# A change to a kernel

A Trainium2 kernel in Tile. Each change is traced through the code before it is run; then its result is given, and at the end why.

## The inputs

From the reference program:

~~~python
D_MODEL = 1024
BATCH = 1
SEQ = 256
DEPTH = 2
CTX_LEN = 256
GRID_W = 64
HEAD_DIM = 64
ROPE_THETA = 10000.0
EPS = 1e-6
Q_BLOCK = 128
N_BRANCH = 4
BRANCH_WIDTH = 256
A_HEADS = 4
A_KV_HEADS = 2
B_HEADS = 4
B_Q_RANK = 256
B_KV_RANK = 128
B_NOPE = 64
B_ROPE = 32
B_V = 64
C_HEADS = 4
C_KV_HEADS = 2
WINDOW = 128
WIN_BLOCK = 128
POOL_WINDOWS = (2, 4, 8, 16)
POOL_GROUPS = 4
POOL_DIM = 64
D_FF = ((8 * D_MODEL + 3 * 256 - 1) // (3 * 256)) * 256
IN_SPLITS = (A_HEADS * HEAD_DIM, A_KV_HEADS * HEAD_DIM, A_KV_HEADS * HEAD_DIM,
             B_Q_RANK, B_KV_RANK, B_ROPE,
             C_HEADS * HEAD_DIM, C_KV_HEADS * HEAD_DIM, C_KV_HEADS * HEAD_DIM,
             POOL_GROUPS * POOL_DIM, N_BRANCH * D_MODEL)
D_IN = sum(IN_SPLITS)
kernel_name = 'hybrid_prefix_diffusion_block'
_drawn_inputs = setup_inputs
def setup_inputs(seed: int = 0) -> dict:
    key = jax.random.key(seed)
    ks = iter(jax.random.split(key, 32))
    f32 = jnp.float32
    L = DEPTH
    def nrm(shape, fan_in):
        return jax.random.normal(next(ks), shape, f32) * fan_in ** -0.5
    def gain(shape, noise=0.02):
        return 1.0 + noise * jax.random.normal(next(ks), shape, f32)
    return {
        'x': jax.random.normal(next(ks), (BATCH, SEQ, D_MODEL), f32),
        'c': jax.random.normal(next(ks), (BATCH, D_MODEL), f32),
        'ctx': jax.random.normal(next(ks), (BATCH, CTX_LEN, D_MODEL), f32),
        'c_ctx': jax.random.normal(next(ks), (D_MODEL,), f32),
        'ada_w': nrm((L, D_MODEL, 6 * D_MODEL), D_MODEL),
        'ada_b': 0.02 * jax.random.normal(next(ks), (L, 6 * D_MODEL), f32),
        'mix_pre_g': gain((L, D_MODEL)),
        'mix_post_g': gain((L, D_MODEL)),
        'ffn_pre_g': gain((L, D_MODEL)),
        'ffn_post_g': gain((L, D_MODEL)),
        'w_in': nrm((L, D_MODEL, D_IN), D_MODEL),
        'a_qn_g': gain((L, HEAD_DIM)),
        'a_kn_g': gain((L, HEAD_DIM)),
        'b_qa_g': gain((L, B_Q_RANK)),
        'b_kva_g': gain((L, B_KV_RANK)),
        'b_w_qb': nrm((L, B_Q_RANK, B_HEADS * (B_NOPE + B_ROPE)), B_Q_RANK),
        'b_w_kvb': nrm((L, B_KV_RANK, B_HEADS * (B_NOPE + B_V)), B_KV_RANK),
        'c_sink': jax.random.normal(next(ks), (L, C_HEADS), f32),
        'd_w_pool': nrm((L, POOL_GROUPS, POOL_DIM, POOL_DIM), POOL_DIM),
        'd_scale': gain((L, POOL_GROUPS * POOL_DIM), 0.1),
        'w_branch': nrm((L, N_BRANCH, BRANCH_WIDTH, D_MODEL), BRANCH_WIDTH),
        'w_out': nrm((L, D_MODEL, D_MODEL), D_MODEL),
        'w_ffn1': nrm((L, D_MODEL, D_FF), D_MODEL),
        'w_ffn3': nrm((L, D_MODEL, D_FF), D_MODEL),
        'w_ffn2': nrm((L, D_FF, D_MODEL), D_FF),
    }
def setup_inputs(seed=0):
    import zlib
    import numpy as np
    out = dict(_drawn_inputs(seed))
    spreads = {}
    factors = {'mix_pre_g': 3.89,
     'mix_post_g': 3.946,
     'ffn_pre_g': 3.545,
     'ffn_post_g': 4.506,
     'a_qn_g': 8.0,
     'a_kn_g': 8.0,
     'b_qa_g': 8.0,
     'b_kva_g': 8.0,
     'c_sink': 8.0}
    for name, (base, spread) in spreads.items():
        noise = np.random.default_rng([zlib.crc32(name.encode()), seed]).standard_normal(out[name].shape)
        drawn = base * np.exp(spread * noise) if base else spread * noise
        out[name] = jnp.asarray(drawn.astype(out[name].dtype))
    for name, factor in factors.items():
        out[name] = (out[name] * factor).astype(out[name].dtype)
    return out
~~~

## The kernel

This version passes the check below.

~~~python
from contextlib import ExitStack
import numpy as np
import concourse.bass as bass
import concourse.tile as tile
from concourse import mybir
F = mybir.dt.float32
R = mybir.dt.float32r
BF = mybir.dt.bfloat16
AF = mybir.ActivationFunctionType
ALU = mybir.AluOpType
AX = mybir.AxisListType
D = 1024
NK = 8
LAYERS = 2
D_FF = 2816
NF = D_FF // 128
C_QA, C_KA, C_QBA, C_KVBA, C_QC, C_KC, C_U, C_G = 0, 256, 512, 768, 928, 1184, 1440, 1696
EPS = 1e-6
WB = 7
RB = 3
TB = 2
AB = 3
ZT = 2
PN = 0
OF = 2
FB = 28
GB = 4
PB = 2
FILL = (2.3, 1.5)
RATE = (1.3, 0.5, 1.0, 0.7)
CUT = (3, 6)
XPOS = (1, 0)
PUMP = ((0, 20, 5, 5, 20, 5), (10, 0, 2.5, 0, 7.5, 0))
NEG = -1e30
def shape_tables():
    t = np.arange(256)
    row, col = (t // 64).astype(np.float32), (t % 64).astype(np.float32)
    def rope(rot):
        n = rot // 4
        inv = np.float32(10000.0) ** (-np.arange(n, dtype=np.float32) / np.float32(n))
        ang = np.concatenate([row[:, None] * inv, col[:, None] * inv], axis=-1).astype(np.float32)
        c, s = np.cos(ang).astype(np.float32), np.sin(ang).astype(np.float32)
        return np.concatenate([c, c, -s, s], axis=-1)
    def tok(a):
        return np.ascontiguousarray(a.reshape(2, 128, -1).transpose(1, 0, 2))
    r64, r32 = tok(rope(64)), tok(rope(32))
    pool = np.zeros((4, 256, 256), np.float32)
    for g, w in enumerate((2, 4, 8, 16)):
        for i in range(256):
            a, b = max(i - w // 2, 0), min(i + w - w // 2, 256)
            pool[g, a:b, i] = np.float32(1) / np.float32(b - a)
            pool[g, i, i] -= 1
    pool = np.ascontiguousarray(pool.reshape(4, 2, 128, 256).transpose(2, 0, 1, 3))
    i = np.arange(128)
    mask = np.zeros((128, 2, 128), np.float32)
    mask[:, 0][i[None, :] > i[:, None]] = NEG
    mask[:, 1][i[None, :] < i[:, None]] = NEG
    return {"rope64": r64, "rope32": r32, "pool": pool, "mask": mask, "ident": np.eye(128, dtype=np.float32)}
class Backbone:
    def __init__(self, tc, ctx, d):
        self.tc, self.nc, self.d = tc, tc.nc, d
        p = lambda name, bufs=1, **k: ctx.enter_context(tc.tile_pool(name=name, bufs=bufs, **k))
        self.const = p("const")
        self.wp = p("w")
        self.hp = p("h")
        self.mp = p("m")
        self.ap_ = p("ada")
        self.small = p("small", 5)
        self.psg = p("psg", 4, space=bass.MemoryType.PSUM)
        self.psa = p("psa", 4, space=bass.MemoryType.PSUM)
    def act(self, out, in_, func=AF.Copy, **k):
        return self.nc.scalar.activation(out, in_, func, **k)
    def tt(self, out, a, b, op):
        return self.nc.vector.tensor_tensor(out=out, in0=a, in1=b, op=op)
    def ts(self, out, a, s1, s2=None, op0=ALU.mult, op1=ALU.add):
        if s2 is None:
            return self.nc.vector.tensor_scalar(out=out, in0=a, scalar1=s1, scalar2=None, op0=op0)
        return self.nc.vector.tensor_scalar(out=out, in0=a, scalar1=s1, scalar2=s2, op0=op0, op1=op1)
    def stt(self, out, a, s, b, op0, op1):
        return self.nc.vector.scalar_tensor_tensor(out=out, in0=a, scalar=s, in1=b, op0=op0, op1=op1)
    def split(self, h, l, src, scale=None):
        if scale is None:
            self.act(h, src)
            self.tt(l, src, h.bitcast(F), ALU.subtract)
        else:
            self.act(h, src, scale=scale)
            self.stt(l, src, scale, h.bitcast(F), ALU.mult, ALU.subtract)
    def sm(self, n, tag):
        return self.small.tile([128, n], F, tag=tag, name=tag)
    def pow_half(self, v, n, tag):
        r = self.sm(n, "r" + tag)
        self.nc.gpsimd.tensor_tensor(out=r, in0=v, in1=self.mhalf[:, 0:n], op=ALU.pow)
        return r
    def rstd(self, ss, n, n_el, tag):
        v = self.sm(n, "v" + tag)
        self.ts(v, ss, 1.0 / n_el, EPS)
        return self.pow_half(v, n, tag)
    def wload(self, src, nk, n):
        raw = self.wp.tile([128, 1024], F, tag="raw", name="raw", bufs=RB)
        rv = raw[:, 0:nk * n].rearrange("p (k n) -> p k n", k=nk)
        self.nc.sync.dma_start(rv, src)
        out, step = [], 512 // n
        for k0 in range(0, nk, step):
            m = min(step, nk - k0)
            h, l = (self.wp.tile([128, 512], R, tag=x, name=x, bufs=WB) for x in ("wh", "wl"))
            self.split(h[:, 0:m * n], l[:, 0:m * n], rv[:, k0:k0 + m].rearrange("p k n -> p (k n)"))
            out += [(h[:, i * n:(i + 1) * n], l[:, i * n:(i + 1) * n]) for i in range(m)]
            self.tick()
        return out
    def tick(self):
        self.due += self.rate
        while self.due >= 1:
            self.due -= 1
            next(self.bg, None)
    def background(self, g, rate):
        self.bg, self.rate, self.due = g, rate, 0.0
    def wunit(self, w, c0, n, k0=0, nk=NK):
        v = w.rearrange("(k p) n -> p k n", p=128)
        out = []
        step = 1024 // n
        for k in range(k0, k0 + nk, step):
            m = min(step, k0 + nk - k)
            out += self.wload(v[:, k:k + m, c0:c0 + n], m, n)
        return out
    def gemm(self, jobs, nk):
        for k in range(nk):
            for ps, lhs, rhs, opens in jobs:
                (ah, al), (bh, bl) = lhs[k], rhs[k]
                mm, last = self.nc.tensor.matmul, k == nk - 1
                mm(ps, ah, bh, start=k == 0 and opens, stop=False, skip_group_check=True)
                mm(ps, ah, bl, start=False, stop=False, skip_group_check=True)
                mm(ps, al, bh, start=False, stop=last, skip_group_check=True)
    def gemm1(self, ps, lhs, rhs):
        self.gemm([(ps, lhs, rhs, True)], len(lhs))
    def tr(self, out, in_):
        k = in_.shape[0]
        self.nc.tensor.transpose(out, in_, self.ident[0:k, 0:k])
    def pg(self):
        return self.psg.tile([128, 512], F, tag="g", name="g")
    def pa(self):
        return self.psa.tile([128, 512], F, tag="a", name="a")
    def setup(self):
        nc, d, c = self.nc, self.d, self.const
        t = lambda shape, name, dt=F: c.tile(shape, dt, name=name, tag=name)
        self.ident = t([128, 128], "ident")
        cin = self.tp.tile([16, 128], F, tag="cin", name="cin")
        nc.sync.dma_start(cin[0:8], d["c"].rearrange("o (k p) -> (o k) p", p=128))
        nc.scalar.dma_start(cin[8:16], d["c_ctx"].rearrange("(k p) -> k p", p=128))
        nc.sync.dma_start(self.ident, d["ident"])
        self.quads = t([128, 32], "quads")
        ones = self.tp.tile([128, 128], F, tag="ones", name="ones")
        nc.vector.memset(ones, 1.0)
        self.onesr = t([128, 128], "onesr", R)
        self.act(self.onesr, ones)
        self.mhalf = t([128, 8], "mhalf")
        nc.vector.memset(self.mhalf, -0.5)
        ps = self.pa()
        self.tr(ps[:, 0:16], cin)
        th, u = t([128, 16], "silu_t"), t([128, 16], "silu_u")
        self.cs = t([128, 2, 8], "cs")
        self.act(th, ps[:, 0:16], AF.Tanh, scale=0.5)
        self.stt(u, th, 1.0, ps[:, 0:16], ALU.add, ALU.mult)
        self.ts(self.cs.rearrange("p a b -> p (a b)"), u, 0.5)
        nc.vector.reduce_sum(self.quads, self.ident.rearrange("p (q c) -> p c q", q=4), axis=AX.X)
    def vectors(self, l):
        d, c, g = self.d, self.const, self.nc.sync.dma_start
        vin = self.tp.tile([85, 128], F, tag=f"vin{l}", name="vin")
        row = lambda a: a[l].rearrange("(k p) -> k p", p=128)
        at = 0
        for name in ("mix_pre_g", "ffn_pre_g", "ada_b", "d_scale", "b_qa_g", "b_kva_g", "mix_post_g", "ffn_post_g"):
            r = row(d[name])
            g(vin[at:at + r.shape[0]], r)
            at += r.shape[0]
        yield
        ps = self.pa()
        self.tr(ps[:, 0:85], vin)
        col = c.tile([128, 85], F, tag=f"cols{l}", name="cols")
        self.act(col, ps[:, 0:85])
        self.cols[l] = dict(mix=col[:, 0:8], ffn=col[:, 8:16], ada=col[:, 16:64], ds=col[:, 64:66],
                            qa=col[:, 66:68], kva=col[:, 68:69], mixp=col[:, 69:77], ffnp=col[:, 77:85])
        yield
    def tables(self):
        nc, d, c, g = self.nc, self.d, self.const, self.nc.sync.dma_start
        t = lambda shape, name, dt=F: c.tile(shape, dt, name=name, tag=name)
        self.r64, self.r32 = t([128, 2, 128], "r64"), t([128, 2, 64], "r32")
        g(self.r64, d["rope64"])
        g(self.r32, d["rope32"])
        mf = self.tp.tile([128, 2, 128], F, tag="mf", name="mf")
        g(mf, d["mask"])
        self.mask, self.identb = t([128, 2, 128], "mask", BF), t([128, 128], "identb", BF)
        nc.vector.tensor_copy(self.mask, mf)
        nc.vector.tensor_copy(self.identb, self.ident)
    def layer_consts(self, l):
        nc, d, c = self.nc, self.d, self.const
        t = lambda shape, name, dt=F: c.tile(shape, dt, name=name, tag=name)
        g = nc.gpsimd.dma_start
        gk = t([128, 2, 64], "gk")
        g(gk[:, 0], d["a_qn_g"][l].partition_broadcast(128))
        g(gk[:, 1], d["a_kn_g"][l].partition_broadcast(128))
        self.gk = gk
        self.rg = t([128, 2, 2, 128], "rg")
        for tt in range(2):
            self.tt(self.rg[:, tt, :, 0:64], gk, self.r64[:, tt:tt + 1, 0:64].to_broadcast([128, 2, 64]), ALU.mult)
            for a, b in ((0, 32), (32, 0)):
                self.tt(self.rg[:, tt, :, 64 + a:96 + a], gk[:, :, b:b + 32],
                        self.r64[:, tt:tt + 1, 64 + a:96 + a].to_broadcast([128, 2, 32]), ALU.mult)
        self.sink, self.nsink = t([128, 4], "sink"), t([128, 4], "nsink")
        g(self.sink, d["c_sink"][l].partition_broadcast(128))
        self.ts(self.nsink, self.sink, -1.0)
        wpl = t([128, 2, 128], "wpl")
        nc.vector.memset(wpl, 0.0)
        for i in range(4):
            o = 64 * (i % 2)
            g(wpl[o:o + 64, i // 2, o:o + 64], d["d_w_pool"][l, i])
        self.wpl = wpl
    def ada_first(self, load, vec):
        w = self.d["ada_w"][0].rearrange("(k p) n -> p k n", p=128)
        raw = {}
        for h in range(2):
            for k in range(0, NK, 2):
                for j in range(2):
                    t = self.tp.tile([128, 2, 512], F, tag="ada", name="ada", bufs=16)
                    self.nc.sync.dma_start(t, w[:, k:k + 2, j * D + h * 512:j * D + h * 512 + 512])
                    raw[j, h, k], raw[j, h, k + 1] = t[:, 0], t[:, 1]
                if h == 0 and k == 2:
                    next(vec)
                if (h, k) == XPOS:
                    load()
        for j in range(2):
            for s in range(2):
                self.mod[0, j, s] = self.const.tile([128, NK], F, tag=f"ada0{j}{s}", name="adac")
        def add(j, h, x, y):
            c = slice(4 * h, 4 * h + 4)
            for s in range(2):
                o = self.mod[0, j, s][:, c]
                self.tt(o, x[:, :, s], o if y is None else y[:, c], ALU.add)
        v = self.vsums()
        for h in range(2):
            cut = (CUT[h], 0)
            ps = [self.pg() for j in range(2)]
            acc = [self.ap_.tile([128, 512], F, tag="acc", name="acc", bufs=2) for s in range(2)]
            for k in range(NK):
                for j in range(2):
                    if k >= cut[j]:
                        self.nc.tensor.matmul(ps[j][0:2], self.cs[:, :, k], raw[j, h, k], start=k == cut[j], stop=k == NK - 1)
                    else:
                        for s in range(2):
                            self.ada_step(acc[s], raw[j, h, k], s, k, self.ts)
            if h == 0:
                next(vec)
            for s in range(2):
                self.quad_sums(v[:, s, 16 * h:16 * h + 16], acc[s])
            pv = self.pg()
            self.fold_quads(pv, v[:, :, 16 * h:16 * h + 16])
            add(0, h, pv[:, 0:8].rearrange("p (s k) -> p k s", s=2), self.cols[0]["ada"])
            for j in range(2):
                row = self.tp.tile([128, 512], F, tag="row", name="row", bufs=4)
                self.act(row[0:2], ps[j][0:2])
                x = pv[:, 8 + 8 * j:16 + 8 * j].rearrange("p (k s) -> p k s", s=2)
                for k in range(4):
                    self.tr(x[:, k], row[0:2, k * 128:(k + 1) * 128])
                add(j, h, x, self.cols[0]["ada"][:, NK:2 * NK] if j else None)
            yield
    def vsums(self):
        return self.small.tile([128, 2, 32], F, tag="vsum", name="vsum", bufs=2)
    def ada_step(self, acc, raw, s, k, first):
        if k == 0:
            first(acc, raw, self.cs[:, s, 0:1])
        else:
            self.stt(acc, raw, self.cs[:, s, k:k + 1], acc, ALU.mult, ALU.add)
    def quad_sums(self, v, acc):
        tr = self.ap_.tile([128, 512], F, tag="araw", name="atr", bufs=AB)
        self.nc.vector.transpose(tr, acc)
        self.nc.vector.reduce_sum(v, tr.rearrange("p (a b) -> p a b", b=32), axis=AX.X)
    def fold_quads(self, ps, v):
        n = v.shape[1] * v.shape[2] // 4
        for i in range(4):
            self.nc.tensor.matmul(ps[32 * i:32 * i + 32, 0:n], self.quads,
                                  v.rearrange("p s (k i) -> p i s k", i=4)[:, i], start=True, stop=True)
    def ada_cols(self, l, j, streams):
        out = {s: self.const.tile([128, NK], F, tag=f"ada{l}{j}{s}", name="adac") for s in streams}
        self.mod.update({(l, j, s): out[s] for s in streams})
        w = self.d["ada_w"][l].rearrange("(k p) n -> p k n", p=128)
        v = self.vsums()
        for h in range(2):
            c = slice(j * D + h * 512, j * D + h * 512 + 512)
            acc = {s: self.ap_.tile([128, 512], F, tag="acc", name="acc", bufs=2) for s in streams}
            for k in range(NK):
                raw = self.ap_.tile([128, 512], F, tag="araw", name="araw", bufs=AB)
                self.nc.sync.dma_start(raw, w[:, k, c])
                for s in streams:
                    self.ada_step(acc[s], raw, s, k, lambda o, x, c: self.act(o, x, scale=c))
                if k < NK - 1:
                    yield
            for s in streams:
                self.quad_sums(v[:, s, 16 * h:16 * h + 16], acc[s])
            yield
        ps = self.pa()
        self.fold_quads(ps, v[:, streams[0]:streams[-1] + 1])
        for i, s in enumerate(streams):
            self.tt(out[s], ps[:, 8 * i:8 * i + 8], self.cols[l]["ada"][:, j * NK:j * NK + 8], ALU.add)
    def ab(self, l, which, s, cs=(slice(0, NK),)):
        o = {"mix": 0, "ffn": 3}[which]
        sc = self.mod[l, o + 1, s]
        for c in cs:
            self.stt(sc[:, c], sc[:, c], 1.0, self.cols[l][which][:, c], ALU.add, ALU.mult)
        return sc, self.mod[l, o, s]
    def gate_rows(self, l, which, streams):
        out = {}
        j, post = {"mix": (2, "mixp"), "ffn": (5, "ffnp")}[which]
        for s in streams:
            g = out[s] = self.tp.tile([128, D], F, tag="G", name="G", bufs=2)
            col = self.mod[l, j, s]
            self.tt(col, col, self.cols[l][post], ALU.mult)
            parts = [self.small.tile([128, NK], dt, tag="gc" + n, name="gc" + n) for dt, n in ((R, "h"), (R, "l"))]
            self.split(parts[0], parts[1], col)
            for h in range(2):
                ps = self.pa()
                for i, p in enumerate(parts):
                    dg = self.wp.tile([128, 512], R, tag="wl" if i else "wh", name="dg", bufs=WB)
                    for k in range(4):
                        self.ts(dg[:, k * 128:(k + 1) * 128], self.ident, p[:, 4 * h + k:4 * h + k + 1].bitcast(F))
                    self.nc.tensor.matmul(ps, self.onesr, dg, start=i == 0, stop=i == 1)
                self.act(g[:, h * 512:h * 512 + 512], ps)
        return out
    def normed(self, x, ss, out):
        v = self.sm(1, "vn")
        self.ts(v, ss[:, 0:1], ss[:, 1:2], EPS, ALU.add, ALU.add)
        r = self.pow_half(v, 1, "n")
        for h in range(2):
            c = slice(h * 512, h * 512 + 512)
            self.ts(out[:, c], x[:, c], r)
    def turn_in(self, t, x, pss, ks):
        for k in ks:
            if k not in pss:
                pss[k] = self.pa()
            for i in range(2):
                o = i * 256 + t * 128
                self.tr(pss[k][:, o:o + 128], x[:, (k + i) * 128:(k + i + 1) * 128])
    def modulated(self, s, pss, ab, h):
        a, b = ab
        c = slice(s * 256, s * 256 + 256)
        for k, ps in pss.items():
            for i in range(2):
                t = self.ap_.tile([128, 256], F, tag="araw", name="hm", bufs=AB)
                src = ps[:, i * 256:(i + 1) * 256]
                sc, bi = a[:, k + i:k + i + 1], b[:, k + i:k + i + 1]
                if i:
                    self.ts(t, src, sc, bi)
                else:
                    self.act(t, src, AF.Identity, scale=sc, bias=bi)
                self.split(h[k + i][0][:, c], h[k + i][1][:, c], t)
    def squares(self, x, junk, tag="ssn"):
        ss = self.sm(2, tag)
        for h in range(2):
            c = slice(h * 512, h * 512 + 512)
            self.act(junk[:, c], x[:, c], AF.Square, scale=1 / 32, accum_out=ss[:, h:h + 1])
        return ss
    def postnorm(self, u, ssp, x, square=True):
        v = self.sm(1, "vp")
        self.nc.vector.reduce_sum(v, ssp, axis=AX.X)
        self.ts(v, v, EPS, op0=ALU.add)
        r = self.pow_half(v, 1, "p")
        ss = self.sm(2, "ssn")
        for h in range(2):
            c = slice(h * 512, h * 512 + 512)
            self.stt(x[:, c], u[:, c], r, x[:, c], ALU.mult, ALU.add)
            if square:
                self.act(u[:, c], x[:, c], AF.Square, scale=1 / 32, accum_out=ss[:, h:h + 1])
        return ss
    def h_tiles(self, name):
        return [tuple(self.hp.tile([128, 512], R, tag="h", name=name, bufs=16) for _ in range(2)) for _ in range(NK)]
    def cols_of(self, h, c):
        return [(a[:, c], b[:, c]) for a, b in h]
    def tok(self, s, t):
        return slice(s * 256 + t * 128, s * 256 + t * 128 + 128)
    def group(self):
        return self.qp.tile([128, 5, 512], R, tag="grp", name="grp", bufs=GB)
    def tok_gemm(self, h, w, n, order, nk):
        out = {}
        for grp in order:
            jobs = []
            for s in grp:
                ps = self.pg()
                for t in range(2):
                    out[s, t] = ps[:, 256 * t:256 * t + n]
                    jobs.append((out[s, t], self.cols_of(h, self.tok(s, t)), w, t == 0))
            self.gemm(jobs, nk)
        return out
    def last_gemm(self, h, w, nk, s, evac, norm):
        for t in range(2):
            ps = self.pg()[:, 0:256]
            self.gemm([(ps, self.cols_of(h, self.tok(s, t)), w, True)], nk)
            evac(3, {(s, t): ps})
            norm(t)
    def z_unit(self, l, c0, n, hs, streams):
        w = self.wunit(self.d["w_in"][l], c0, n)
        return self.tok_gemm(hs, w, n, [streams], NK).items()
    def put_v(self, grps, s, t, ps):
        o = (2 * s + t) * 128
        for g, grp in enumerate(grps):
            v = grp[:, 4, o:o + 128]
            self.split(v[:, 0:64], v[:, 64:128], ps[:, g])
    def z_gqa(self, l, kind, cq, hs, qs):
        zq = {(s, t): self.qp.tile([128, 6, 64], F, tag="zq", name="zq", bufs=4) for s in (0, 1) for t in range(2)}
        for (s, t), ps in self.z_unit(l, cq, 256, hs, qs):
            self.act(zq[s, t][:, 0:4].rearrange("p a b -> p (a b)"), ps)
        yield 5.2 * len(qs)
        grps = [self.group() for _ in range(2)]
        for (s, t), ps in self.z_unit(l, cq + 256, 256, hs, (0, 1)):
            z = zq[s, t]
            self.act(z[:, 4:6].rearrange("p a b -> p (a b)"), ps[:, 0:128])
            self.put_v(grps, s, t, ps[:, 128:256].rearrange("p (g d) -> p g d", g=2))
            h0 = 0 if s in qs else 4
            zz = z[:, h0:6]
            n = 6 - h0
            if kind == "A":
                sq = self.qp.tile([128, 6, 64], F, tag="zt", name="zsq", bufs=ZT)
                self.tt(sq[:, 0:n], zz, zz, ALU.mult)
                ss = self.sm(8, "ssq")
                self.nc.vector.reduce_sum(ss[:, 0:n], sq[:, 0:n], axis=AX.X)
                r = self.rstd(ss[:, 0:n], n, 64, "q")
                self.tt(zz, zz, r.unsqueeze(2).to_broadcast([128, n, 64]), ALU.mult)
                if s == 1:
                    for a, b, j in ((h0, 4, 0), (4, 6, 1)):
                        if b > a:
                            self.tt(z[:, a:b], z[:, a:b], self.gk[:, j:j + 1].to_broadcast([128, b - a, 64]), ALU.mult)
            if s == 0:
                parts = ((0, 4, self.rg[:, t, 0:1]), (4, 6, self.rg[:, t, 1:2])) if kind == "A" else ((0, 6, self.r64[:, t:t + 1]),)
                self.rope(z, parts, 64)
        yield 10.4
        self.zq, self.grps = zq, grps
    def qk_gqa(self, qs):
        zq, grps = self.zq, self.grps
        pss = {}
        for b in (2, 0, 1):
            ps = self.pa()
            for s in (qs if b < 2 else (0, 1)):
                for t in range(2):
                    self.tr(ps[:, self.tok(s, t)], zq[s, t][:, 2 * b:2 * b + 2].rearrange("p a b -> p (a b)"))
            if b == 2:
                for g in range(2):
                    k = ps[64 * g:64 * g + 64]
                    self.split(grps[g][0:64, 2], grps[g][0:64, 3], k)
                    self.act(grps[g][64:128, 2], k)
            else:
                n = 256 * len(qs)
                grp, q0, q1 = grps[b], ps[0:64, 0:n], ps[64:128, 0:n]
                for a, q in enumerate((q0, q1)):
                    self.split(grp[0:64, a, 0:n], grp[64:128, a, 0:n], q)
        return grps
    def rope(self, z, parts, n):
        h = n // 2
        t2 = self.qp.tile([128, 6, 64], F, tag="zt", name="zt", bufs=ZT)
        for a, b, tab in parts:
            w = b - a
            bc = lambda x, m: x.to_broadcast([128, w, m])
            self.tt(t2[:, a:b, 0:h], z[:, a:b, h:n], bc(tab[:, :, n:n + h], h), ALU.mult)
            self.tt(t2[:, a:b, h:n], z[:, a:b, 0:h], bc(tab[:, :, n + h:2 * n], h), ALU.mult)
            self.tt(z[:, a:b, 0:n], z[:, a:b, 0:n], bc(tab[:, :, 0:n], n), ALU.mult)
        a, b = parts[0][0], parts[-1][1]
        self.tt(z[:, a:b, 0:n], z[:, a:b, 0:n], t2[:, a:b, 0:n], ALU.add)
    def scores(self, kind, grp, a, qc, kc):
        if kind == "B":
            q = lambda i: grp[0:96, i, qc]
            k = lambda i: grp[0:96, 2 + i, kc]
            return [(q(0), k(0)), (q(0), k(1)), (q(1), k(0))]
        return [(grp[:, a, qc], grp[:, 2, kc]), (grp[0:64, a, qc], grp[0:64, 3, kc])]
    def soft(self, kind, grp, a, head, s, qt):
        nc = self.nc
        scale = 96 ** -0.5 if kind == "B" else 0.125
        kc = slice(256, 512) if s else slice(0, 512)
        nk = kc.stop - kc.start
        ps = self.pa()
        mms = self.scores(kind, grp, a, self.tok(s, qt), kc)
        masked = kind == "C" and s == 0
        for i, (x, y) in enumerate(mms):
            nc.tensor.matmul(ps[:, 0:nk], x, y, start=i == 0, stop=i == len(mms) - 1 and not masked)
        if masked:
            m0 = 128 - 128 * qt
            nc.tensor.matmul(ps[:, m0:m0 + 128], self.identb, self.mask[:, qt], start=False, stop=True)
        nm = self.sm(1, "nm")
        nc.vector.reduce_max(nm, ps[:, 0:nk], axis=AX.X)
        if kind == "C":
            self.ts(nm, nm, -scale, self.nsink[:, head:head + 1], ALU.mult, ALU.min)
        else:
            self.ts(nm, nm, -scale)
        p = self.qp.tile([128, 512], F, tag="p", name="p", bufs=PB)[:, 0:nk]
        sm = self.sm(1, "sume")
        self.act(p, ps[:, 0:nk], AF.Exp, scale=scale, bias=nm, accum_out=sm)
        if kind == "C":
            e = self.sm(1, "esink")
            self.act(e, self.sink[:, head:head + 1], AF.Exp, bias=nm)
            self.tt(sm, sm, e, ALU.add)
        ri = self.sm(1, "rinv")
        nc.vector.reciprocal(ri, sm)
        if (2 * head + qt) % 4 < PN:
            self.act(p, p, scale=ri)
        else:
            self.ts(p, p, ri)
        return p
    def attend(self, kind, heads, ot, streams):
        nc = self.nc
        units = [(i, s, qt) for s in streams for i in range(len(heads)) for qt in range(2)]
        f = {}
        def turn(u, p):
            i, s, qt = u
            nkt = p.shape[1] // 128
            if qt == 0:
                self.pt = [self.qp.tile([128, 4, 256], R, tag=n, name=n, bufs=2) for n in ("pth", "ptl")]
            ps = self.pa()
            for k in range(nkt):
                self.tr(ps[:, k * 128:(k + 1) * 128], p[:, k * 128:(k + 1) * 128])
            w = slice(qt * 128, qt * 128 + 128)
            self.split(self.pt[0][:, 0:nkt, w], self.pt[1][:, 0:nkt, w], ps[:, 0:nkt * 128].rearrange("p (k q) -> p k q", q=128))
            return self.pt
        def values(u, pt):
            i, s, qt = u
            grp, a, head = heads[i]
            kts = (2, 3) if s else (0, 1, 2, 3)
            po = self.pa()
            n = len(kts)
            for j in range(2):
                for k in range(n):
                    nc.tensor.matmul(po[:, 0:256], grp[:, 4, kts[k] * 128:kts[k] * 128 + 128], pt[j][:, k],
                                     start=j == 0 and k == 0, stop=j == 1 and k == n - 1)
            e = head % 2
            if e == 0:
                f[s] = self.qp.tile([128, 256], F, tag="of", name="of", bufs=OF)
            r = slice(64 * e, 64 * e + 64)
            self.act(f[s][r], po[64:128, 0:256])
            self.tt(f[s][r], po[0:64, 0:256], f[s][r], ALU.add)
            if e == 1:
                c = slice(s * 256, s * 256 + 256)
                self.split(ot[0][:, head // 2, c], ot[1][:, head // 2, c], f[s])
        ps = {}
        late = None
        for j in range(len(units) + 1):
            if j < len(units):
                i, s, qt = units[j]
                grp, a, head = heads[i]
                ps[j] = self.soft(kind, grp, a, head, s, qt)
            if late:
                values(*late)
                late = None
            if j:
                u = units[j - 1]
                pt = turn(u, ps.pop(j - 1))
                if u[2] == 1:
                    late = (u, pt)
                yield FILL[u[1]]
        values(*late)
    def o_tiles(self):
        return [self.qp.tile([128, 2, 512], R, tag="o", name="o", bufs=4) for _ in range(2)]
    def z_mla(self, l, hs, qs):
        nc = self.nc
        both = (0, 1)
        cols = self.cols[l]
        bw = self.group().rearrange("p a b -> p (a b)")
        wq = [bw[:, 768 * i:768 * i + 768].rearrange("p (k n) -> p k n", k=2) for i in range(2)]
        wk = [bw[:, 1536 + 512 * i:2048 + 512 * i] for i in range(2)]
        raw = self.wp.tile([128, 1024], F, tag="raw", name="raw", bufs=RB)
        vq = raw[:, 0:768].rearrange("p (k n) -> p k n", k=2)
        nc.sync.dma_start(vq, self.d["b_w_qb"][l].rearrange("(k p) n -> p k n", p=128))
        for k in range(2):
            x = vq[:, k].rearrange("p (h e) -> p h e", h=4)
            for (a, b), (o, n) in (((0, 64), (0, 256)), ((64, 96), (256, 128))):
                y = [w[:, k, o:o + n].rearrange("p (h e) -> p h e", h=4) for w in wq]
                self.split(y[0], y[1], x[:, :, a:b])
        raw = self.wp.tile([128, 1024], F, tag="raw", name="raw", bufs=RB)
        nc.sync.dma_start(raw[:, 0:512], self.d["b_w_kvb"][l])
        x = raw[:, 0:512].rearrange("p (h e) -> p h e", h=4)
        for i in range(2):
            y = [w[:, 256 * i:256 * i + 256].rearrange("p (h e) -> p h e", h=4) for w in wk]
            self.split(y[0], y[1], x[:, :, 64 * i:64 * i + 64])
        qT4 = self.group()
        kvl = self.qp.tile([128, 512], R, tag="kvl", name="kvl")
        qT = [(qT4[:, 0], qT4[:, 1]), (qT4[:, 2], qT4[:, 3]), (qT4[:, 4], kvl)]
        def latent(ps, n, s, t, slot):
            sq = self.qp.tile([128, 256], F, tag="zt", name="lsq", bufs=ZT)
            ss = self.sm(1, "ssl")
            self.act(sq[:, 0:n], ps[:, 0:n], AF.Square, accum_out=ss)
            r = self.rstd(ss, 1, n, "l")
            y = self.ap_.tile([128, 512], F, tag="acc", name="zl", bufs=2)
            self.act(y[:, 0:n], ps[:, 0:n], scale=r)
            pt = self.pa()
            for k in range(n // 128):
                self.tr(pt[:, k * 128:(k + 1) * 128], y[:, k * 128:(k + 1) * 128])
            c = self.tok(s, t)
            for k in range(n // 128):
                g = cols["qa"][:, k:k + 1] if n == 256 else cols["kva"]
                self.split(qT[slot + k][0][:, c], qT[slot + k][1][:, c], pt[:, k * 128:(k + 1) * 128], scale=g)
        w = self.wunit(self.d["w_in"][l], C_QBA, 416)
        part = lambda s: w if s in qs else self.cols_of(w, slice(256, 416))
        pss = {(s, t): self.pg() for s in both for t in range(2)}
        self.gemm([(pss[s, t][:, 0 if s in qs else 256:416], self.cols_of(hs, self.tok(s, t)), part(s), True)
                   for s, t in pss], NK)
        zr = {}
        for (s, t), ps in pss.items():
            latent(ps[:, 256:384], 128, s, t, 2)
            if s in qs:
                latent(ps, 256, s, t, 0)
            z = zr[s, t] = self.qp.tile([128, 5, 32], F, tag="zr", name="zr", bufs=4)
            self.act(z[:, 4], ps[:, 384:416])
        lat = lambda slot, c: (qT[slot][0][:, c], qT[slot][1][:, c])
        for s in both:
            for t in range(2):
                z = zr[s, t]
                if s in qs:
                    ps = self.pg()
                    self.gemm1(ps[:, 0:128], [lat(k, self.tok(s, t)) for k in range(2)],
                               [(wq[0][:, k, 256:384], wq[1][:, k, 256:384]) for k in range(2)])
                    self.act(z[:, 0:4].rearrange("p a b -> p (a b)"), ps[:, 0:128])
                if s == 0:
                    self.rope(z, ((0, 5, self.r32[:, t:t + 1]),), 32)
        self.mla = wq, wk, lat, zr
    def qk_mla(self, pair, qs):
        wq, wk, lat, zr = self.mla
        grps = [self.group() for _ in range(2)]
        m = slice(pair * 128, pair * 128 + 128)
        n = 256 * len(qs)
        pq, pk = self.pa(), self.pa()
        self.gemm1(pq[:, 0:n], [(wq[0][:, k, m], wq[1][:, k, m]) for k in range(2)], [lat(k, slice(0, n)) for k in range(2)])
        for e in range(2):
            self.split(grps[e][0:64, 0, 0:n], grps[e][0:64, 1, 0:n], pq[64 * e:64 * e + 64, 0:n])
        self.gemm1(pk, [(wk[0][:, m], wk[1][:, m])], [lat(2, slice(0, 512))])
        for e in range(2):
            self.split(grps[e][0:64, 2], grps[e][0:64, 3], pk[64 * e:64 * e + 64])
        pq, pk = self.pa(), self.pa()
        for s in (0, 1):
            for t in range(2):
                if s in qs:
                    self.tr(pq[0:64, self.tok(s, t)], zr[s, t][:, 2 * pair:2 * pair + 2].rearrange("p a b -> p (a b)"))
                self.tr(pk[0:32, self.tok(s, t)], zr[s, t][:, 4])
        for e in range(2):
            g = grps[e]
            self.split(g[64:96, 0, 0:n], g[64:96, 1, 0:n], pq[32 * e:32 * e + 32, 0:n])
            self.split(g[64:96, 2], g[64:96, 3], pk[0:32])
        vm = slice(256 + pair * 128, 256 + pair * 128 + 128)
        ps = self.pa()
        for s in (0, 1):
            for t in range(2):
                c = self.tok(s, t)
                self.gemm([(ps[:, c], [lat(2, c)], [(wk[0][:, vm], wk[1][:, vm])], s + t == 0)], 1)
                self.put_v(grps, s, t, ps[:, c].rearrange("p (g d) -> p g d", g=2))
        return [(grps[e], 0, 2 * pair + e) for e in range(2)]
    def z_pool(self, l, hs, streams):
        band = self.qp.tile([128, 5, 512], F, tag="grp", name="band", bufs=GB)
        bv = band.rearrange("p a b -> p (a b)")[:, 0:2048].rearrange("p (g t n) -> p g t n", g=4, t=2)
        self.nc.gpsimd.dma_start(bv, self.d["pool"])
        u = {}
        w, self.first_w = self.first_w or self.wunit(self.d["w_in"][l], C_U, 256), None
        for (s, t), ps in self.tok_gemm(hs, w, 256, [streams], NK).items():
            u[s, t] = self.qp.tile([128, 256], F, tag="zq", name="u", bufs=4)
            self.act(u[s, t], ps)
        self.u = u, bv
    def pool(self, l, streams, ot):
        nc = self.nc
        u, bv = self.u
        for s in streams:
            c = slice(s * 256, s * 256 + 256)
            for pair in range(2):
                ps = self.pa()
                for e in range(2):
                    g = 2 * pair + e
                    for t in range(2):
                        nc.tensor.matmul(ps[64 * e:64 * e + 64, 0:256], u[s, t][:, g * 64:g * 64 + 64], bv[:, g, t],
                                         start=t == 0, stop=t == 1)
                pm = self.qp.tile([128, 256], F, tag="of", name="pm", bufs=OF)
                self.act(pm, ps[:, 0:256])
                ps = self.pa()
                nc.tensor.matmul(ps[:, 0:256], self.wpl[:, pair], pm, start=True, stop=True)
                self.split(ot[0][:, pair, c], ot[1][:, pair, c], ps[:, 0:256], scale=self.cols[l]["ds"][:, pair:pair + 1])
    def gates(self, l, b, hs, streams, ot, m, first, mT):
        n = 256 * len(streams)
        ns = [(x[:, 0:n], y[:, 0:n]) for x, y in hs]
        on = [(ot[0][:, k, 0:n], ot[1][:, k, 0:n]) for k in range(2)]
        fs = lambda w, f: [(x[:, f * 128:f * 128 + 128], y[:, f * 128:f * 128 + 128]) for x, y in w]
        for cb in range(4):
            wg = self.wunit(self.d["w_in"][l], C_G + b * D + cb * 256, 256)
            pl = [self.pg() for _ in range(2)]
            self.gemm([(pl[f][:, 0:n], fs(wg, f), ns, True) for f in range(2)], NK)
            yield 5.2 * len(streams)
            th = []
            for f in range(2):
                th.append(self.qp.tile([128, 512], F, tag="th", name="th", bufs=TB)[:, 0:n])
                self.act(th[f], pl[f][:, 0:n], AF.Tanh, scale=0.5)
            wb = self.wunit(self.d["w_branch"][l, b], cb * 256, 256, 0, 2)
            pp = [self.pg() for _ in range(2)]
            self.gemm([(pp[f][:, 0:n], fs(wb, f), on, True) for f in range(2)], 2)
            for f in range(2):
                ft = 2 * cb + f
                mm = m[ft]
                if first:
                    self.stt(mm, th[f], 1.0, pp[f][:, 0:n], ALU.add, ALU.mult)
                else:
                    self.stt(th[f], th[f], 1.0, pp[f][:, 0:n], ALU.add, ALU.mult)
                    self.tt(mm, mm, th[f], ALU.add)
                    if mT is not None:
                        self.split(mT[ft][0][:, 0:n], mT[ft][1][:, 0:n], mm, scale=0.5)
            yield 1.3 * len(streams)
    def mixer(self, l, xs, hs, streams):
        tc = self.tc
        with ExitStack() as st:
            self.qp = self.tp = st.enter_context(tc.tile_pool(name=f"mix{l}", bufs=1))
            ots = {}
            n = 256 * len(streams)
            m, mT = [], []
            def fill():
                for j, (b, name) in enumerate(((3, "D"), (0, "A"), (1, "B"), (2, "C"))):
                    while name not in done:
                        yield None
                    if not m:
                        t = [self.mp.tile([128, D], F, tag="m", name="m", bufs=4) for _ in range(NK * n // D)]
                        m.extend(t[f * n // D][:, f * n % D:f * n % D + n] for f in range(NK))
                    if j == 3:
                        mT.extend(self.h_tiles("mT"))
                    yield from self.gates(l, b, hs, streams, ots[name], m, j == 0, mT if j == 3 else None)
                    spent.add(name)
            done, spent, gen, left = set(), set(), fill(), [0.0]
            def run(main):
                for t in main:
                    left[0] += t
                    while left[0] > 0:
                        c = next(gen)
                        if c is None:
                            break
                        left[0] -= c
            def o_tiles(after):
                while after not in spent:
                    left[0] -= next(gen)
                return self.o_tiles()
            def drain(g):
                for _ in g:
                    pass
            def heads(grps, hs_):
                return [(grps[h // 2], h % 2, h) for h in hs_]
            def pump(t):
                run([t])
            P = PUMP[l]
            for x in "DA":
                ots[x] = self.o_tiles()
            self.z_pool(l, hs, streams)
            self.pool(l, streams, ots["D"])
            done.add("D")
            drain(self.z_gqa(l, "A", C_QA, hs, streams))
            pump(P[0])
            ga = self.qk_gqa(streams)
            pump(P[1])
            self.z_mla(l, hs, streams)
            pump(P[2])
            self.rate = RATE[1]
            run(self.attend("A", heads(ga, range(4)), ots["A"], streams))
            done.add("A")
            b0 = self.qk_mla(0, streams)
            pump(P[3])
            ots["B"] = o_tiles("D")
            run(self.attend("B", b0, ots["B"], streams))
            b1 = self.qk_mla(1, streams)
            drain(self.z_gqa(l, "C", C_QC, hs, streams))
            pump(P[4])
            run(self.attend("B", b1, ots["B"], streams))
            done.add("B")
            gc = self.qk_gqa(streams)
            pump(P[5])
            ots["C"] = o_tiles("A")
            run(self.attend("C", heads(gc, range(4)), ots["C"], streams))
            done.add("C")
            self.rate = RATE[2]
            drain(gen)
        with ExitStack() as st:
            self.tp = st.enter_context(tc.tile_pool(name=f"out{l}", bufs=1))
            while (l, 3, 0) not in self.mod:
                next(self.bg)
            g1 = self.gate_rows(l, "mix", streams)
            ys = {(s, t): self.tp.tile([128, D], F, tag="y", name="y", bufs=4) for s in streams for t in range(2)}
            ssp = {k: self.sm(4, "sspp") for k in ys}
            def evac(cb, pss):
                c = slice(cb * 256, cb * 256 + 256)
                for k, ps in pss.items():
                    sq = self.tp.tile([128, 256], F, tag="sq2", name="sq2", bufs=2)
                    self.act(sq, ps, AF.Square, scale=1 / 32, accum_out=ssp[k][:, cb:cb + 1])
                    self.tt(ys[k][:, c], ps, g1[k[0]][:, c], ALU.mult)
            for cb in range(4):
                w = self.wunit(self.d["w_out"][l], cb * 256, 256)
                if cb < 3:
                    evac(cb, self.tok_gemm(mT, w, 256, [streams], NK))
            drain(self.bg)
            ab2 = {s: self.ab(l, "ffn", s) for s in streams}
            h2 = self.h_tiles("h2")
            for s in streams:
                if l == 0:
                    xs[s] = self.load_x(s)
                pss = {}
                def norm(t):
                    y, x = ys[s, t], xs[s][t]
                    self.normed(x, self.postnorm(y, ssp[s, t], x), y)
                    self.turn_in(t, y, pss, range(0, NK, 2))
                self.last_gemm(mT, w, NK, s, evac, norm)
                self.modulated(s, pss, ab2[s], h2)
        return h2
    def load_x(self, s, queue=None):
        src = self.d["ctx" if s else "x"][0]
        out = []
        for t in range(2):
            x = self.mp.tile([128, D], F, tag="m", name="x", bufs=4)
            (queue or self.nc.gpsimd).dma_start(x, src[t * 128:(t + 1) * 128])
            out.append(x)
        return out
    def ffn(self, l, xs, h2, streams, after, square=True):
        tc = self.tc
        n = 256 * len(streams)
        w1, w3, w2 = self.d["w_ffn1"][l], self.d["w_ffn3"][l], self.d["w_ffn2"][l]
        st = ExitStack()
        fp = self.tp = st.enter_context(tc.tile_pool(name=f"ffn{l}", bufs=1))
        g2 = None
        ys = {(s, t): fp.tile([128, D], F, tag="y", name="y", bufs=4) for s in streams for t in range(2)}
        ssp = {k: self.sm(4, "sspp") for k in ys}
        hn = [(x[:, 0:n], y[:, 0:n]) for x, y in h2]
        fs = lambda w, f: [(x[:, f * 128:f * 128 + 128], y[:, f * 128:f * 128 + 128]) for x, y in w]
        half = NF // 2
        for f0 in (0, half):
            G = []
            for fb in range(f0, f0 + half, 2):
                nf = min(2, f0 + half - fb)
                pss = []
                for w in (w1, w3):
                    wu = self.wunit(w, fb * 128, nf * 128)
                    ps = [self.pg()[:, 0:n] for _ in range(nf)]
                    for c in [slice(s * 256, s * 256 + 256) for s in streams] if fb == 0 else [slice(0, n)]:
                        self.gemm([(ps[f][:, c], fs(wu, f), self.cols_of(hn, c), c.start == 0) for f in range(nf)], NK)
                    if w is w1:
                        ths = []
                        for f in range(nf):
                            th = fp.tile([128, 512], F, tag="th", name="th", bufs=TB)[:, 0:n]
                            self.act(th, ps[f], AF.Tanh, scale=0.5)
                            self.stt(th, th, 1.0, ps[f], ALU.add, ALU.mult)
                            ths.append(th)
                for f in range(nf):
                    self.stt(ths[f], ths[f], 0.5, ps[f], ALU.mult, ALU.mult)
                    gh, gl = (fp.tile([128, 512], R, tag="G2", name="g2", bufs=FB)[:, 0:n] for _ in range(2))
                    self.split(gh, gl, ths[f])
                    G.append((gh, gl))
                if g2 is None and f0:
                    g2 = self.gate_rows(l, "ffn", streams)
            def evac(cb, pss):
                c = slice(cb * 256, cb * 256 + 256)
                for k, ps in pss.items():
                    y = ys[k][:, c]
                    if f0 == 0:
                        self.act(y, ps)
                    else:
                        self.tt(y, ps, y, ALU.add)
                        sq = fp.tile([128, 256], F, tag="sq2", name="sq2", bufs=2)
                        self.act(sq, y, AF.Square, scale=1 / 32, accum_out=ssp[k][:, cb:cb + 1])
                        self.tt(y, y, g2[k[0]][:, c], ALU.mult)
            for cb in range(4):
                w = self.wunit(w2, cb * 256, 256, f0, half)
                if cb < 3 or not f0:
                    evac(cb, self.tok_gemm(G, w, 256, [streams], half))
        for _ in self.bg:
            pass
        for s in streams:
            step = after(s)
            self.last_gemm(G, w, half, s, evac,
                           lambda t: step(t, ys[s, t], self.postnorm(ys[s, t], ssp[s, t], xs[s][t], square)))
            step(2, None, None)
        st.close()
    def run(self):
        tc = self.tc
        self.mod = {}
        xs, both = {}, (0, 1)
        def ada_all(l, js, streams):
            for j in js:
                yield from self.ada_cols(l, j, streams)
        self.background(iter(()), 0)
        with tc.tile_pool(name="start", bufs=1) as self.tp:
            self.setup()
            self.cols = {}
            vec = [self.vectors(l) for l in range(LAYERS)]
            tmp = {s: [self.tp.tile([128, D], F, tag="xs", name="xs", bufs=4) for _ in range(2)] for s in both}
            first = self.ada_first(lambda: xs.update({s: self.load_x(s, self.nc.sync) for s in both}), vec[0])
            h1 = self.h_tiles("h1")
            next(first)
            for s in both:
                for t in range(2):
                    self.normed(xs[s][t], self.squares(xs[s][t], tmp[s][t]), tmp[s][t])
            next(first)
            for h in range(2):
                for s in both:
                    ab = self.ab(0, "mix", s, (slice(4 * h, 4 * h + 4),))
                    pss = {}
                    for t in range(2):
                        self.turn_in(t, tmp[s][t], pss, (4 * h, 4 * h + 2))
                    self.modulated(s, pss, ab, h1)
                if not h:
                    self.first_w = self.wunit(self.d["w_in"][0], C_U, 256)
            self.tables()
            self.layer_consts(0)
            for _ in vec[1]:
                pass
        self.background(ada_all(0, (2, 3, 4), both), RATE[0])
        h2 = self.mixer(0, xs, h1, both)
        h1 = []
        def to_next(s):
            if not h1:
                h1.extend(self.h_tiles("h1"))
            pss = {}
            def step(t, y, ss):
                if t < 2:
                    self.normed(xs[s][t], ss, y)
                    self.turn_in(t, y, pss, range(0, NK, 2))
                else:
                    self.modulated(s, pss, self.ab(1, "mix", s), h1)
            return step
        def steps():
            yield from ada_all(0, (5,), both)
            yield from ada_all(1, (0, 1), both)
            yield from ada_all(1, (2, 3, 4, 5), (0,))
        self.background(steps(), RATE[3])
        self.ffn(0, xs, h2, both, to_next)
        self.layer_consts(1)
        h2 = self.mixer(1, xs, h1, (0,))
        def store(s):
            def step(t, y, ss):
                for h in range(2 if t < 2 else 0):
                    c = slice(h * 512, h * 512 + 512)
                    self.nc.sync.dma_start(self.d["out"][0, t * 128:(t + 1) * 128, c], xs[s][t][:, c])
            return step
        self.ffn(1, xs, h2, (0,), store, square=False)
_INS = ['x', 'c', 'ctx', 'c_ctx', 'ada_w', 'ada_b', 'mix_pre_g', 'mix_post_g', 'ffn_pre_g', 'ffn_post_g',
        'w_in', 'a_qn_g', 'a_kn_g', 'b_qa_g', 'b_kva_g', 'b_w_qb', 'b_w_kvb', 'c_sink', 'd_w_pool', 'd_scale',
        'w_branch', 'w_out', 'w_ffn1', 'w_ffn3', 'w_ffn2']
def build(shapes):
    import concourse.bacc as bacc
    nc = bacc.Bacc("TRN2", target_bir_lowering=False, num_devices=1)
    d = {n: nc.dram_tensor(f"in_{n}_dram", s, F, kind="ExternalInput").ap() for n, s in shapes.items()}
    d["out"] = nc.dram_tensor("out_0_dram", (1, 256, D), F, kind="ExternalOutput").ap()
    with tile.TileContext(nc, schedule_with_timeline_sim=True) as tc, ExitStack() as ctx:
        Backbone(tc, ctx, d).run()
    return nc
def kernel(**inputs):
    from concourse.bass_utils import run_bass_kernel_spmd
    arrays = {n: np.ascontiguousarray(inputs[n]) for n in _INS}
    arrays.update(shape_tables())
    nc = build({n: a.shape for n, a in arrays.items()})
    r = run_bass_kernel_spmd(nc, [{f"in_{n}_dram": a for n, a in arrays.items()}], core_ids=[0])
    return r.results[0]["out_0_dram"]
~~~

## The check

Each version is built for the chip and then run in the instruction-level simulator with its race detector on. The run must end, and the outputs must be finite and agree with the reference within bounds. A version can fail by a data race, a semaphore race, a deadlock, NaN or inf, wrong values, a read of memory that it has not written, or a refusal by the build. The simulator fills memory that was never written with NaN and refuses most reads of bytes that still belong to an earlier tile. Tile gives a tile its slot at its first write; tiles of one tag take their slots in the order in which the code first writes them, while other ready work may be reordered; a deadlock over slots is found when the kernel is built. The race detector takes semaphore waits and drains, with what follows from them, as order. Queue order serves between TensorE's matmuls and transposes, except in the row-tile case below; on another engine it does not order a compute instruction's write after an earlier compute instruction's read, whatever the distance. It also counts as data races, when nothing orders them, two engines on one PSUM bank and 32-partition quadrant, reads included; two matmuls from different row tiles of one tiling mode into one bank and quadrant; and two Pool instructions in which different Q7 cores both read or both write the same 16 partitions, the cores being counted from each operand's start partition. A wait on an engine's compute instruction covers its earlier compute instructions. Most reads of SBUF or PSUM bytes last written under another tensor's name are refused, padding included.

## Change 1, to the kernel above

~~~diff
--- before.py
+++ after.py
@@ -342,7 +342,7 @@
         c = slice(s * 256, s * 256 + 256)
         for k, ps in pss.items():
             for i in range(2):
-                t = self.ap_.tile([128, 256], F, tag="araw", name="hm", bufs=AB)
+                t = self.ap_.tile([128, 256], F, tag="hm", name="hm", bufs=3)
                 src = ps[:, i * 256:(i + 1) * 256]
                 sc, bi = a[:, k + i:k + i + 1], b[:, k + i:k + i + 1]
                 if i:
~~~

### Trace

1. The diff has one hunk, in `modulated`. The tile `t` leaves tag "araw" (`bufs=AB`, 3 slots of 2048 B, set by the [128,512] tiles) and joins a new tag "hm" in the same pool `self.ap_`: shape [128,256] F, `bufs=3`. PSUM, semaphores written by hand, indices and operands are unchanged.

2. Who writes and reads the new tile? Either `self.ts(t, src, sc, bi)` or `self.act(t, src, AF.Identity, ...)` writes all 256 columns. Then `self.split(h[k + i][0][:, c], h[k + i][1][:, c], t)` reads it twice, on ScalarE and VectorE. Every byte read has been written under the tile's own name, and 256 columns match the width of `c`.

3. Can the three "hm" slots deadlock? With k = 0, 2, 4, 6 and i = 0, 1, a full call makes eight tiles. Tiles 0 to 2 take the three slots, and each later tile waits until the split of a tile that holds a slot frees it. Each split needs only its h slots, which that tag already provides, and its own `t`. Every holder is released without a later "hm" tile, so there is no cycle.

4. Does removing "hm" from "araw" break something there? `raw` in `ada_cols` and `tr` in `quad_sums` still rotate through three slots. `raw` is consumed by `ada_step`, and `tr` by the `reduce_sum` that follows it. The old interleaving with "hm" only added waits, and Tile derives the remaining ones from the accesses. No order is lost.

5. Does the space still fit? "araw" keeps its 3 × 2048 B because other users need that size, so the hunk adds 3 × 1024 = 3072 B per partition. `self.ap_` is open for the whole kernel, so the addition lies beside every phase pool.

6. Persistent pools, in bytes per partition, with each slot rounded up to 32 B:
 - w: raw 3 × 4096 = 12288; wh and wl 2 × 7 × 2048 = 28672; together 40960.
 - h: 16 × 2048 = 32768.
 - m: 4 × 4096 = 16384.
 - ada: acc 4096, araw 6144, hm 3072; together 13312.
 - small: 18 tags (vq, rq, vl, rl, vn, rn, vp, rp, ssq, ssn, ssl, nm, sume, esink, rinv, sspp, gch, gcl) × 5 × 32 = 2880; vsum 2 × 256 = 512; together 3392.
 - const: ident 512, quads 128, onesr 512, mhalf 32, silu_t, silu_u and cs 192, two cols 704, r64 1024, r32 512, mask 512, identb 256, gk 512, rg 2048, sink and nsink 64, wpl 1024, twenty ada columns 640; together 8672.
 The sum is 115488; before the change it was 112416.

7. The start pool: cin 512, ones 512, vin0 and vin1 1024, mf 1024, ada 16 × 4096 = 65536, row 8192, xs 16384; together 93184. The total is 208672.

8. The mix pool: zq 4 × 1536 = 6144; grp 4 × 10240 = 40960; zt 3072; p 4096; pth and ptl 4 × 4096 = 16384; of 2048; o 4 × 4096 = 16384; kvl 2048; zr 4 × 640 = 2560; th 4096; together 97792. Before the change the total was 210208; now it is 213280.

9. What is the limit? The Trainium skill's SBUF page gives 224 KiB active per partition on trn2, less 16 KiB of DMA-descriptor scratch: 208 KiB, or 212992 B. The start phase fits with 4320 B left. The mix phase had 2784 B left and now exceeds the limit by 288 B.

10. Might some tags not yet exist when mix opens, which would spare 288 B? For "mix0" that could be asked of the later ada columns and of vp, rp, sspp, gch and gcl. For "mix1" all are in place: `steps()` is exhausted by `for _ in self.bg` in the first `ffn`, and the first mix, out and ffn phases used every small tag. The full 213280 B stand there. The margin does rest on the 32 B rounding; unrounded small tiles would save over 1.5 KiB.

11. The ffn pool: y 16384, th 4096, G2 57344, G 8192, sq2 2048; together 88064, total 203552, which fits. The out pool is far smaller.

12. Weighing: data flow, ordering and slot rotation close in steps 2 to 4. The one fault is the space in the mixer phase, 288 B past 208 KiB, met at build before any instruction runs. The forecast is a refusal for lack of SBUF, with residual doubt over the exact padding and reserve.

Verdict before the run: the build refuses it (chance of passing: 16 in 100).

### Result

The version was refused by the build.

~~~text
ValueError: Not enough space for pool "mix0" with 95.5 kb per partition, max_allocated=0 in MemoryType.SB. There was 95.0625 kb per partition left
  Pool allocated at kernel.py:705
  line 946, in kernel: nc = build({n: a.shape for n, a in arrays.items()})
  line 939, in build: with tile.TileContext(nc, schedule_with_timeline_sim=True) as tc, ExitStack() as ctx:
~~~

## Trying a fix

Step 9 found this fault. The message gives "mix0" 95.5 kb, step 8's 97792 B, against 95.0625 kb left, so the shortfall is 448 B, not 288. The 3072 B of "hm" cause it. Two slots return 1024 B and keep the separate tag.

~~~diff
--- before.py
+++ after.py
@@ -343,5 +343,5 @@
         for k, ps in pss.items():
             for i in range(2):
-                t = self.ap_.tile([128, 256], F, tag="hm", name="hm", bufs=3)
+                t = self.ap_.tile([128, 256], F, tag="hm", name="hm", bufs=2)
                 src = ps[:, i * 256:(i + 1) * 256]
                 sc, bi = a[:, k + i:k + i + 1], b[:, k + i:k + i + 1]
~~~

With two slots, 96.0625 kb is left for the 95.5 kb of "mix0", a margin of 576 B; "mix1" asks for the same tags, and the start and ffn pools are smaller. Each "hm" tile now waits until one of the two slots is free, and the split of a tile that holds one needs no later "hm" tile, so no cycle arises. The remaining risk is a fault hidden behind the refused build. Chance of passing: 93 in 100.

The patched version passed the check.

The run confirms that two "hm" slots fit every SBUF pool and bring no deadlock, race or wrong value; it was not run on a chip. The patch cures the shortage and keeps the separate tag. It gives up the third slot, so a tile must wait until one of two slots, not three, is free. The pass does not show which allocation or limit accounts for the 160 B between 288 and 448.

## Why change 1 failed

The rule that decides the case is the message's: a pool must fit in the space left per partition when it is placed. The slot sizes follow from the code: tiles of one tag share `bufs` slots, each as large as the tag's largest tile.

Before the change, "hm" borrowed the "araw" slots, which the [128, 512] tiles `raw` and `atr` make 2048 B each whether or not `modulated` uses them. The mixer's pool then had 2624 B to spare.

On a chip. The build refuses this version, so no program exists and nothing reaches a chip.

The trace in hindsight. Steps 5, 8 and 9 decided it, and step 8's sum for the mix pool is exact. Step 9's "exceeds the limit by 288 B", repeated in step 12, is false: the shortfall is 448 B. Step 9's "had 2784 B left" should be 2624 B. Its "4320 B left" for the start phase is too high as well if the same space is left there, which the message, given for "mix0", does not itself show: 97344 B less step 7's 93184 B leaves 4160 B. All three errors are the same 160 B. The listed tiles do recount to step 6's 115488 B, so either an allocation or some padding went uncounted or the usable limit lies below 212992 B; the message does not show which. The result settles step 10's doubts: the refusal comes at "mix0", so the later tags and the small-tile padding spare nothing that would save the build. The patched version's 576 B margin holds by the message's own figure and does not rest on step 6's sum.

To carry over. When a tile moves from a shared tag to its own tag in a long-lived pool, take the bytes of the new slots less whatever the old tag's slots shrink by. Add this growth to the long-lived pools together with the largest phase pool, and compare the sum with the space per partition. When the sum is counted by hand, treat a margin of a few hundred bytes as uncertain.
